# A change to a kernel

A Trainium2 kernel in Tile. Each change is traced through the code before it is run; then its result is given, and at the end why.

## The inputs

From the reference program:

~~~python
D_MODEL = 1024
BATCH = 1
SEQ = 256
DEPTH = 2
ATT_HEADS = 8
ATT_HEAD_DIM = 64
ATT_WIDTH = ATT_HEADS * ATT_HEAD_DIM
MOBA_BLOCK = 256
MOBA_TOPK = 3
MOBA_Q_CHUNK = 32
RET_HEADS = 4
RET_HEAD_DIM = 128
RET_WIDTH = RET_HEADS * RET_HEAD_DIM
RET_CHUNK = 128
ROPE_BASE = 10000.0
IN_PROJ_WIDTH = 3 * ATT_WIDTH + 4 * RET_WIDTH
D_FF = 2816
N_EXPERTS = 8
TOP_K = 2
EXPERT_D_FF = 2816
MOE_GROUP = 128
EPS = 1e-6
kernel_name = "hymba_moba_retnet_moe_adaln"
_drawn_inputs = setup_inputs
def setup_inputs(seed: int = 0) -> dict:
    key = jax.random.key(seed)
    ks = jax.random.split(key, 20)
    n_dense = (DEPTH + 1) // 2
    n_moe = DEPTH // 2
    D = D_MODEL
    def nrm(k, shape, scale):
        return jax.random.normal(k, shape, jnp.float32) * scale
    return {
        "x": nrm(ks[0], (BATCH, SEQ, D), 1.0),
        "c": nrm(ks[1], (BATCH, D), 1.0),
        "norm_mix_g": 1.0 + nrm(ks[2], (DEPTH, D), 0.05),
        "norm_ffn_g": 1.0 + nrm(ks[3], (DEPTH, D), 0.05),
        "ada_w": nrm(ks[4], (DEPTH, D, 6 * D), 0.5 * D ** -0.5),
        "ada_b": nrm(ks[5], (DEPTH, 6 * D), 0.02),
        "w_in": nrm(ks[6], (DEPTH, D, IN_PROJ_WIDTH), D ** -0.5),
        "w_out": nrm(ks[7], (DEPTH, ATT_WIDTH + RET_WIDTH, D), (ATT_WIDTH + RET_WIDTH) ** -0.5),
        "att_out_g": 1.0 + nrm(ks[8], (DEPTH, ATT_WIDTH), 0.05),
        "ret_out_g": 1.0 + nrm(ks[9], (DEPTH, RET_WIDTH), 0.05),
        "ffn_w_gate": nrm(ks[10], (n_dense, D, D_FF), D ** -0.5),
        "ffn_w_up": nrm(ks[11], (n_dense, D, D_FF), D ** -0.5),
        "ffn_w_down": nrm(ks[12], (n_dense, D_FF, D), D_FF ** -0.5),
        "router_w": nrm(ks[13], (n_moe, D, N_EXPERTS), D ** -0.5),
        "moe_w_gate": nrm(ks[14], (n_moe, N_EXPERTS, D, EXPERT_D_FF), D ** -0.5),
        "moe_w_up": nrm(ks[15], (n_moe, N_EXPERTS, D, EXPERT_D_FF), D ** -0.5),
        "moe_w_down": nrm(ks[16], (n_moe, N_EXPERTS, EXPERT_D_FF, D), EXPERT_D_FF ** -0.5),
        "final_norm_g": 1.0 + nrm(ks[17], (D,), 0.05),
    }
def setup_inputs(seed=0):
    import zlib
    import numpy as np
    out = dict(_drawn_inputs(seed))
    spreads = {}
    factors = {'ret_out_g': 3.415, 'att_out_g': 3.289, 'norm_ffn_g': 3.251}
    for name, (base, spread) in spreads.items():
        noise = np.random.default_rng([zlib.crc32(name.encode()), seed]).standard_normal(out[name].shape)
        drawn = base * np.exp(spread * noise) if base else spread * noise
        out[name] = __import__('jax').numpy.asarray(drawn.astype(out[name].dtype))
    for name, factor in factors.items():
        out[name] = (out[name] * factor).astype(out[name].dtype)
    return out
~~~

## The kernel

This version passes the check below. Parts that the changes do not touch are left out, as marked.

~~~python
import math
from contextlib import ExitStack
import numpy as np
import concourse.bass as bass
import concourse.tile as tile
from concourse import mybir
from concourse._compat import with_exitstack
F32 = mybir.dt.float32
F32R = mybir.dt.float32r
BF = mybir.dt.bfloat16
I32 = mybir.dt.int32
U32 = mybir.dt.uint32
AF = mybir.ActivationFunctionType
OP = mybir.AluOpType
AX = mybir.AxisListType
D = 1024
KD = 8
NF = 11
NE = 8
EPS = 1e-6
RAW_BUFS = 5
SH1, SC1, G1, SH2, SC2, G2 = range(6)
IN_COLS = {"q_a": 0, "k_a": 512, "v_a": 1024, "q_r": 1536, "k_r": 2048, "v_r": 2560, "g_r": 3072}
IN_ORDER = ("v_a", "v_r", "q_a", "k_a", "q_r", "k_r", "g_r")
def _interleave(pe, ada):
    out, j = [], 0
    for i, u in enumerate(pe):
        out.append(u)
        while j < len(ada) and (j + 1) * len(pe) <= (i + 1) * len(ada):
            out.append(ada[j])
            j += 1
    return out + ada[j:]
def unit_list():
    def ada(l, *vs):
        return [("ada", l, v, u) for v in vs for u in range(4)]
    def w_in(l, order=IN_ORDER):
        us = []
        for n in order:
            kind = "qk" if n in ("q_a", "k_a") else "in"
            us += [(kind, l, IN_COLS[n], h) for h in range(2)]
        return us
    def swiglu(e):
        us = [("gu", e, 0, 0), ("gu", e, 0, 1)]
        for c in range(NF):
            if c + 1 < NF:
                us += [("gu", e, c + 1, 0), ("gu", e, c + 1, 1)]
            us.append(("dn", e, c, 0))
        return us
    def w_out(l):
        return [("out", l, p, n) for p in range(2) for n in range(2)]
    us = []
    for j in range(4):
        us += [("ada0", 0, 0, j), ("ada0", 0, 1, j), ("vq", 0, 0, j)]
        if j % 2:
            us.append(("in", 0, IN_COLS["k_a"], j // 2))
    us += _interleave(w_in(0, ("v_r", "q_r", "k_r", "g_r")), ada(0, G1, SH2, SC2)) + w_out(0)
    us += _interleave(swiglu(-1), ada(0, G2) + ada(1, SH1, SC1, G1, SH2, SC2))
    us += _interleave(w_in(1), ada(1, G2)) + w_out(1)
    for e in range(NE):
        us += swiglu(e)
    return us
UNITS = unit_list()
N_MAIN = len(UNITS)
C_C, C_NMG, C_NFG, C_AG, C_RG, C_RW, C_AB = 0, 8, 24, 40, 48, 56, 120
N_COLS = 216
K_ID, K_COS, K_SIN, K_DM, K_TRI, K_IOTA, K_I8, K_FOLD = 0, 128, 384, 640, 1664, 1792, 1920, 1928
N_K = K_FOLD + 64
@with_exitstack
def tile_hymba_moba_retnet_moe_adaln(
    ctx: ExitStack,
    tc: tile.TileContext,
    x: bass.AP,
    w: bass.AP,
    ada_b: bass.AP,
    cols: bass.AP,
    final_g: bass.AP,
    kf: bass.AP,
    kb: bass.AP,
    out: bass.AP,
):
    nc = tc.nc
    V, S, PE, PL = nc.vector, nc.scalar, nc.tensor, nc.gpsimd
    cst = ctx.enter_context(tc.tile_pool(name="cst", bufs=1))
    sb = ctx.enter_context(tc.tile_pool(name="sb", bufs=1))
    pp = ctx.enter_context(tc.tile_pool(name="pp", bufs=1, space=bass.MemoryType.PSUM))
    ctx.enter_context(tc.manual_schedule())
    def big(tag, shape, dt=F32, bufs=1):
        return sb.tile(shape, dt, tag=tag, name=tag, bufs=bufs)
    def small(n, tag, bufs=2, dt=F32):
        return sb.tile([128, n], dt, tag=tag, name=tag, bufs=bufs)
    class Ring:
        def __init__(self, tiles):
            self.tiles, self.i = tiles, 0
        def __call__(self):
            t = self.tiles[self.i % len(self.tiles)]
            self.i += 1
            return t
    def pool_bank():
        return pp.tile([128, 512], F32, tag="mm", name="mm", bufs=4)
    src = {"mm": pool_bank}
    def bank(tag="mm"):
        if tag == "mm":
            return src["mm"]()
        return pp.tile([128, 512], F32, tag=tag, name=tag, bufs=1)
    raws = [cst.tile([128, 2048], F32, name=f"raw{i}") for i in range(RAW_BUFS)]
    his = [cst.tile([128, 2048], F32R, name=f"hi{i}") for i in range(3)]
    los = [cst.tile([128, 2048], F32R, name=f"lo{i}") for i in range(3)]
    acc_t, acc_done = {}, []
    class Stream:
        dma = split = part = ready = used = held = 0
        def copy(self):
            o = Stream()
            o.__dict__.update(self.__dict__)
            return o
        def load(self):
            if self.dma < N_MAIN:
                nc.sync.dma_start(raws[self.dma % RAW_BUFS], w[self.dma])
                self.dma += 1
        def can_step(self):
            if self.split >= N_MAIN:
                return False
            return UNITS[self.split][0].startswith("ada") or self.ready < self.used + 3 - self.held
        def step(self):
            u = UNITS[self.split]
            t = raws[self.split % RAW_BUFS]
            p = self.part
            last = 1
            if u[0] == "ada":
                _, l, v, q = u
                if q == 0 and p == 0:
                    acc_t[l, v] = big("acc", [128, D], F32, 2)
                    if v in (G1, G2):
                        gates[l, v] = big("gate", [128, D], F32, 2)
                        nc.scalar.dma_start(gates[l, v], bass.AP(tensor=ada_b.tensor,
                                                                 offset=ada_b.offset + (6 * l + v) * D,
                                                                 ap=[[0, 128], [1, D]]))
                mul_acc(acc_t[l, v], t[:, p * D:(p + 1) * D], 2 * q + p)
                if q == 3 and p == 1:
                    acc_done.append((l, v, self.used + 2))
            elif u[0] == "ada0":
                _, _, h, j = u
                mul_acc(acc_t[j], t[:, p * 512:(p + 1) * 512], 4 * h + p)
                last = 3
            else:
                c = slice(p * D, (p + 1) * D)
                hi, lo = his[self.ready % 3][:, c], los[self.ready % 3][:, c]
                S.activation(hi, t[:, c], AF.Copy)
                V.tensor_tensor(lo, t[:, c], hi.bitcast(F32), OP.subtract)
                self.ready += p
            self.part += 1
            if p == last:
                self.part = 0
                self.split += 1
                self.load()
        def get(self, n=1):
            self.held = 0
            while self.ready < self.used + n:
                self.step()
            us = [(his[(self.used + i) % 3], los[(self.used + i) % 3]) for i in range(n)]
            self.used += n
            self.held = n
            return us
    cur = {"st": Stream()}
    def get(n=1):
        us = cur["st"].get(n)
        return us if n > 1 else us[0]
    def pump(n=1, free=0):
        st = cur["st"]
        st.held -= free
        if n and st.ready <= st.used and st.held < 2:
            n += 1
        for _ in range(n):
            if st.can_step():
                st.step()
    def mul_acc(a, wt, k):
        if k == 0:
            V.tensor_scalar(a, wt, csilu[:, 0:1], None, op0=OP.mult)
        else:
            V.scalar_tensor_tensor(a, wt, csilu[:, k:k + 1], a, op0=OP.mult, op1=OP.add)
    xs = cst.tile([128, 2, D], F32)
    ct = cst.tile([128, N_COLS], F32)
    kt = cst.tile([128, N_K], F32)
    kbt = cst.tile([128, 256], BF)
    S.dma_start(ct, cols)
    S.dma_start(kt[:, 0:128], kf[:, 0:128])
    xr = x.rearrange("(t p) d -> p t d", p=128)
    for t in range(2):
        nc.sync.dma_start(xs[:, t], xr[:, t])
    for _ in range(RAW_BUFS):
        cur["st"].load()
    ident = kt[:, K_ID:K_ID + 128]
    cosb = kt[:, K_COS:K_COS + 256].rearrange("p (t c) -> p t c", t=2)
    sinb = kt[:, K_SIN:K_SIN + 256].rearrange("p (t c) -> p t c", t=2)
    dmask = kt[:, K_DM:K_DM + 1024].rearrange("p (h c) -> p h c", h=4)
    tri = kt[:, K_TRI:K_TRI + 128]
    iota = kt[:, K_IOTA:K_IOTA + 128]
    iota8 = kt[:, K_I8:K_I8 + 8]
    fold = kt[:, K_FOLD:K_FOLD + 64]
    identb = kbt[:, 0:128]
    cmask = kbt[:, 128:256]
    ones = cst.tile([128, 128], F32)
    PL.memset(ones, 1.0)
    mhalf = cst.tile([128, 8], F32)
    PL.memset(mhalf, -0.5)
    for p in range(2):
        a = big("acc", [128, D], F32, 2)
        for q in range(2):
            acc_t[2 * p + q] = a[:, 512 * q:512 * q + 512]
    csilu = cst.tile([128, 8], F32)
    S.activation(csilu, ct[:, C_C:C_C + 8], AF.Silu)
    gates = {}
    ab = {(l, i): cst.tile([128, 16], F32, name=f"ab{l}{i}") for l in range(2) for i in range(2)}
    def bias_cols(l, v, ps, k0, k1):
        t = ab[l, 0 if v < 3 else 1]
        b0 = C_AB + 48 * l + 8 * v
        bias = ct[:, b0 + k0:b0 + k1]
        if v in (SH1, SH2):
            V.tensor_tensor(t[:, 8 + k0:8 + k1], ps, bias, OP.add)
        else:
            g0 = (C_NMG if v == SC1 else C_NFG) + 8 * l
            V.scalar_tensor_tensor(t[:, k0:k1], ps, 1.0, bias, op0=OP.add, op1=OP.add)
            V.tensor_tensor(t[:, k0:k1], t[:, k0:k1], ct[:, g0 + k0:g0 + k1], OP.mult)
    def red_cols(l, v):
        a = acc_t[l, v]
        ps = bank()
        for k in range(KD):
            PE.matmul(ps[:, k:k + 1], a[:, k * 128:(k + 1) * 128], ones[:, 0:1], start=True, stop=True)
        bias_cols(l, v, ps[:, 0:8], 0, 8)
    def red_gate(l, v):
        a, g = acc_t[l, v], gates[l, v]
        for n in range(2):
            c = slice(n * 512, (n + 1) * 512)
            ps = bank()
            PE.matmul(ps, ones, a[:, c], start=True, stop=True)
            V.tensor_tensor(g[:, c], ps, g[:, c], OP.add)
    def flush_acc(now=False):
        while acc_done and (now or acc_done[0][2] <= cur["st"].used):
            l, v, _ = acc_done.pop(0)
            (red_gate if v in (G1, G2) else red_cols)(l, v)
            if (l, v) == (1, SC2):
                router_prep()
    def rstd(ss, n, width):
        v = small(8, "rv", 4)
        r = small(8, "rr", 4)
        V.tensor_scalar(v[:, :n], ss[:, :n], 1.0 / width, EPS, op0=OP.mult, op1=OP.add)
        PL.tensor_tensor(r[:, :n], v[:, :n], mhalf[:, :n], op=OP.pow)
        return r
    def x_rstd(t):
        ss = small(3, "ss", 4)
        for n in range(2):
            j = big("wp", [128, 512], F32, 4)
            S.activation(j, xs[:, t, n * 512:(n + 1) * 512], AF.Square, accum_out=ss[:, n:n + 1])
        V.tensor_tensor(ss[:, 2:3], ss[:, 0:1], ss[:, 1:2], OP.add)
        return rstd(ss[:, 2:3], 1, D)
    def x_scale(t, r, eng=None):
        xn = []
        for b in range(2):
            xb = big("wf", [128, 512], F32, 3)
            src_x = xs[:, t, b * 512:(b + 1) * 512]
            if eng is S:
                S.activation(xb, src_x, AF.Copy, scale=r[:, 0:1])
            else:
                V.tensor_scalar(xb, src_x, r[:, 0:1], None, op0=OP.mult)
            xn.append(xb)
        return xn
    def x_transpose(t, xn):
        bs = []
        for b in range(2):
            ps = bank(("da", "db", "dc", "dd")[2 * t + b])
            for k in range(4):
                PE.transpose(ps[:, k * 128:(k + 1) * 128], xn[b][:, k * 128:(k + 1) * 128], ident)
            bs.append(ps)
        return bs
    def split_store(hf, hi, lo):
        V.tensor_copy(hi, hf)
        V.tensor_tensor(lo, hf, hi.bitcast(F32), OP.subtract)
    def norm_affine(bs, t, key, hh, hl):
        a = ab[key]
        for b in range(2):
            hf = big("wp", [128, 4, 128], F32, 4)
            for k in range(4):
                kk = 4 * b + k
                S.activation(hf[:, k, :], bs[b][:, k * 128:(k + 1) * 128], AF.Identity,
                             bias=a[:, 8 + kk:9 + kk], scale=a[:, kk:kk + 1])
            sl = (slice(None), slice(4 * b, 4 * b + 4), slice(t * 128, (t + 1) * 128))
            split_store(hf, hh[sl], hl[sl])
    def mm3(ps, xh, xl, wh, wl, first, last):
        PE.matmul(ps, xh, wh, start=first, stop=False)
        PE.matmul(ps, xh, wl, start=False, stop=False)
        PE.matmul(ps, xl, wh, start=False, stop=last)
    def cut(u, k):
        return u[0].rearrange("p (k n) -> p k n", k=k), u[1].rearrange("p (k n) -> p k n", k=k)
    fills = []
    def tick(n=1):
        if fills:
            f = fills.pop(0)
            if f is not None:
                f()
        pump(n)
    def hT_pair(tag_h="H", tag_l="L"):
        return big(tag_h, [128, 8, 256], F32R), big(tag_l, [128, 8, 256], F32R)
    def residual(t, n, ps, g):
        c = slice(n * 512, (n + 1) * 512)
        tmp = big("wp", [128, 512], F32, 4)
        V.tensor_tensor(tmp, ps, g[:, c], OP.mult)
        V.tensor_tensor(xs[:, t, c], xs[:, t, c], tmp, OP.add)
    def mixer(l, hh, hl, begin, after):
        def tok(t, k):
            return hh[:, k, t * 128:(t + 1) * 128], hl[:, k, t * 128:(t + 1) * 128]
        def tok_unit(ps, u, half, t):
            wh, wl = cut(u, 4)
            for kk in range(4):
                k = 4 * half + kk
                xh, xl = tok(t, k)
                mm3(ps[t], xh, xl, wh[:, kk], wl[:, kk], k == 0, k == 7)
                if kk % 2:
                    tick()
        def tok_chunk(ps=None, halves=(0, 1)):
            ps = ps or [bank(), bank()]
            for half in halves:
                u = get()
                for t in range(2):
                    tok_unit(ps, u, half, t)
                flush_acc()
            return ps
        def tr_evac(dst, m0, ps, scale):
            S.activation(dst[:, m0:m0 + 2, :], ps.rearrange("p (m n) -> p m n", m=2), AF.Copy, scale=scale)
        def tr_mm(o, wh, wl, c, k, kk, skip=False):
            PE.matmul(o, wh[:, kk, c], hh[:, k, :], start=k == 0 and not skip, stop=False, skip_group_check=True)
            PE.matmul(o, wl[:, kk, c], hh[:, k, :], start=False, stop=False, skip_group_check=True)
            PE.matmul(o, wh[:, kk, c], hl[:, k, :], start=False, stop=k == 7, skip_group_check=True)
        def tr_chunk(dst, scale):
            for half in range(2):
                ps = bank()
                u = get()
                wh, wl = cut(u, 8)
                for m in range(2):
                    for k in range(8):
                        tr_mm(ps[:, m * 256:(m + 1) * 256], wh, wl, slice(m * 128, (m + 1) * 128), k, k)
                        if k % 4 == 3:
                            pump()
                tr_evac(dst, 2 * half, ps, scale)
                flush_acc()
        u1 = big("U1", [128, 2, 2, 512])
        va, oa = u1[:, 0], u1[:, 1]
        u0 = big("U0", [128, 2, 4, 256])
        qT, kT = u0[:, 0], u0[:, 1]
        def put(dst, ps, func=AF.Copy):
            for t in range(2):
                S.activation(dst[:, t], ps[t], func)
        if l == 0:
            pv = [bank("da"), bank("db")]
            pq = [bank("dc"), bank("dd")]
            pk = [bank(), bank()]
            for j in range(4):
                u = begin(j)
                wh, wl = cut(u, 2)
                for part in range(3):
                    wp = (wh, wl, wh)[part]
                    for kk in range(2):
                        k = 2 * j + kk
                        for t in range(2):
                            PE.matmul(pv[t], tok(t, k)[part // 2], wp[:, kk, 0:512],
                                      start=k == 0 and part == 0, stop=k == 7 and part == 2)
                for m in range(4):
                    for kk in range(2):
                        k = 2 * j + kk
                        tr_mm(pq[m // 2][:, (m % 2) * 256:(m % 2) * 256 + 256], wh, wl,
                              slice(512 + m * 128, 640 + m * 128), k, kk, skip=m % 2 == 1)
                if j % 2 == 0:
                    mid0(j)
                else:
                    u = get()
                    wh, wl = cut(u, 4)
                    for m in range(4):
                        for kk in range(4):
                            k = 2 * (j - 1) + kk
                            tr_mm(pk[m // 2][:, (m % 2) * 256:(m % 2) * 256 + 256], wh, wl,
                                  slice(m * 128, (m + 1) * 128), k, kk, skip=m % 2 == 1)
                        if m == 1 and kk == 3:
                            mid0(j)
            put(va, pv)
            for m in range(2):
                tr_evac(qT, 2 * m, pq[m], 0.125)
                tr_evac(kT, 2 * m, pk[m], 1.0)
            first = None
        else:
            pv, pr = [bank(), bank()], [bank(), bank()]
            us = get(3)
            for t in range(2):
                for half in range(2):
                    tok_unit(pv, us[half], half, t)
                if t == 0:
                    begin(1)
                tok_unit(pr, us[2], 0, t)
            pump(4, 3)
            put(va, pv)
            first = pr
# ... lines 399 to 403 left out
        def att_s(h):
            pb, pr = (h % 2) * 64, h // 2
            ps = bank(("da", "db")[h % 2])
            q, k = qT[pb:pb + 64, pr, :], kT[pb:pb + 64, pr, :]
            PE.matmul(ps[:, 0:128], q[:, 0:128], k[:, 0:128], start=True, stop=False, skip_group_check=True)
# ... lines 409 to 413 left out
            V.tensor_reduce(m[:, 1:2], ps[:, 128:384], AX.X, OP.max, negate=True)
            p = big("oh" if h % 2 else "fl", [128, 384], F32, 2)
            S.activation(p[:, 0:128], ps[:, 0:128], AF.Exp, bias=m[:, 0:1], accum_out=sums[:, h:h + 1])
            S.activation(p[:, 128:384], ps[:, 128:384], AF.Exp, bias=m[:, 1:2], accum_out=sums[:, 8 + h:9 + h])
            Pt[h] = p
        def att_t(h):
            ps = bank(("dc", "dd")[h % 2])
            p = Pt.pop(h)
            for b in range(3):
                PE.transpose(ps[:, b * 128:(b + 1) * 128], p[:, b * 128:(b + 1) * 128], ident)
            pT = big("fh", [128, 384], F32, 2)
            S.activation(pT, ps[:, 0:384], AF.Copy)
            TPt[h] = (ps, pT)
        def att_pv(h):
            ps, pT = TPt.pop(h)
            vs = slice(h * 64, (h + 1) * 64)
            PE.matmul(ps[:, 384:448], pT[:, 0:128], va[:, 0, vs], start=True, stop=True)
            PE.matmul(ps[:, 448:512], pT[:, 128:256], va[:, 0, vs], start=True, stop=False)
            PE.matmul(ps[:, 448:512], pT[:, 256:384], va[:, 1, vs], start=False, stop=True)
            V.reciprocal(rs[:, h:h + 9:8], sums[:, h:h + 9:8])
            for t in range(2):
                i = 8 * t + h
                S.activation(oa[:, t, vs], ps[:, 384 + 64 * t:448 + 64 * t], AF.Copy, scale=rs[:, i:i + 1])
        def att_step(i):
            def f():
                if i < 8:
                    att_s(i)
                if 0 <= i - 2 < 8:
                    att_t(i - 2)
                if 0 <= i - 3 < 8:
                    att_pv(i - 3)
            return f
        u4 = {}
        def att_norm():
            ss = small(2, "ssa", 1)
            for t in range(2):
                j = big("wp", [128, 512], F32, 4)
                S.activation(j, oa[:, t, :], AF.Square, accum_out=ss[:, t:t + 1])
            r = rstd(ss, 2, 512)
            for t in range(2):
                V.tensor_scalar(oa[:, t, :], oa[:, t, :], r[:, t:t + 1], None, op0=OP.mult)
        def head_out(srct, t, ps, hi, lo, g0):
            for k in range(4):
                PE.transpose(ps[:, k * 128:(k + 1) * 128], srct[:, t, k * 128:(k + 1) * 128], ident)
            hf = big("wp", [128, 4, 128], F32, 4)
            for k in range(4):
                S.activation(hf[:, k, :], ps[:, k * 128:(k + 1) * 128], AF.Copy, scale=ct[:, g0 + k:g0 + k + 1])
            split_store(hf, hi[:, :, t * 128:(t + 1) * 128], lo[:, :, t * 128:(t + 1) * 128])
        def att_out(t):
            def f():
                if t == 0:
                    u4["a"] = big("U4", [128, 2, 4, 256], F32R)
                o = u4["a"]
                head_out(oa, t, bank(("dc", "dd")[t]), o[:, 0], o[:, 1], C_AG + 4 * l)
            return f
        att = [att_step(i) for i in range(11)] + [att_norm, None, None, att_out(0), att_out(1)]
        def rotary(dst, ps):
            put(dst, ps)
            for t in range(2):
                d4 = dst[:, t].rearrange("p (h c) -> p h c", h=4)
                tmp = big("wp", [128, 4, 128], F32, 4)
                V.tensor_tensor(tmp[:, :, 0:64], d4[:, :, 64:128],
                                sinb[:, t, None, 0:64].to_broadcast([128, 4, 64]), OP.mult)
                V.tensor_tensor(tmp[:, :, 64:128], d4[:, :, 0:64],
                                sinb[:, t, None, 64:128].to_broadcast([128, 4, 64]), OP.mult)
                V.tensor_tensor(d4, d4, cosb[:, t, None, :].to_broadcast([128, 4, 128]), OP.mult)
                V.tensor_tensor(d4, d4, tmp, OP.add)
        rT, sT, inn = {}, {}, {}
        def ret_t(h):
            ps = bank(("da", "db")[h % 2])
            c = slice(h * 128, (h + 1) * 128)
            for i, (s, t) in enumerate(((qr, 0), (qr, 1), (kr, 0), (kr, 1))):
                PE.transpose(ps[:, i * 128:(i + 1) * 128], s[:, t, c], ident)
            r = big("wp", [128, 512], F32, 4)
            S.activation(r, ps, AF.Copy)
            rT[h] = r
        def ret_s(h):
            ps = bank(("dc", "dd")[h % 2])
            r = rT.pop(h)
            PE.matmul(ps[:, 0:256], r[:, 256:384], r[:, 0:256], start=True, stop=True)
            PE.matmul(ps[:, 256:384], r[:, 384:512], r[:, 128:256], start=True, stop=True)
            s = big("fl" if h < 2 else "wf", [128, 384], F32, 2 if h < 2 else 3)
            V.tensor_tensor(s[:, 0:256], ps[:, 0:256], dmask[:, h, :], OP.mult)
            V.tensor_tensor(s[:, 256:384], ps[:, 256:384], dmask[:, h, 0:128], OP.mult)
            sT[h] = s
        def ret_step(i):
            def f():
                if i < 4:
                    ret_t(i)
                if 0 <= i - 1 < 4:
                    ret_s(i - 1)
            return f
        def ret_inner(h):
            if h == 0:
                inn[0], inn[1] = bank("da"), bank("db")
            s = sT.pop(h)
            c = slice(h * 128, (h + 1) * 128)
            PE.matmul(inn[0][:, c], s[:, 0:128], vr[:, 0, c], start=True, stop=True)
            PE.matmul(inn[1][:, c], s[:, 128:256], vr[:, 0, c], start=True, stop=False)
            PE.matmul(inn[1][:, c], s[:, 256:384], vr[:, 1, c], start=False, stop=True)
        rr = {}
        def ret_stats():
            ss = small(8, "ssr", 1)
            for t in range(2):
                j = big("wp", [128, 512], F32, 4)
                for h in range(4):
                    c = slice(h * 128, (h + 1) * 128)
                    S.activation(j[:, c], inn[t][:, c], AF.Square, accum_out=ss[:, 4 * t + h:4 * t + h + 1])
            rr[0] = rstd(ss, 8, 128)
        def ret_mult(t):
            for h in range(4):
                c = slice(h * 128, (h + 1) * 128)
                V.scalar_tensor_tensor(orr[:, t, c], inn[t][:, c], rr[0][:, 4 * t + h:4 * t + h + 1], gr[:, t, c],
                                       op0=OP.mult, op1=OP.mult)
        def ret_out(t):
            if t == 0:
                u4["r"] = big("U0", [128, 2, 4, 256], F32R)
            o = u4["r"]
            head_out(orr, t, bank(("dc", "dd")[t]), o[:, 0], o[:, 1], C_RG + 4 * l)
        att = [None, None] + att
        if l == 0:
            fills.extend(att)
            put(vr, tok_chunk())
        else:
            put(vr, tok_chunk(first, (1,)))
            tr_chunk(qT, 0.125)
            tr_chunk(kT, 1.0)
            fills.extend(att)
        u2 = big("U2", [128, 2, 2, 512])
        qr, kr = u2[:, 0], u2[:, 1]
        orr = qr
        rotary(qr, tok_chunk())
        rotary(kr, tok_chunk())
        fills.extend(ret_step(i) for i in range(5))
        fills.extend([lambda: (ret_inner(0), ret_inner(1)), lambda: (ret_inner(2), ret_inner(3)), ret_stats])
        put(gr, tok_chunk(), AF.Silu)
        pw = {(t, n): bank() for n in range(2) for t in range(2)}
        def out_unit(t, n, o, u, first, last, f=None):
            wh, wl = cut(u, 4)
            c = slice(t * 128, (t + 1) * 128)
            for k in range(4):
                mm3(pw[t, n], o[:, 0, k, c], o[:, 1, k, c], wh[:, k], wl[:, k], first and k == 0, last and k == 3)
                if f is not None and k % 2:
                    f()
        while len(fills) > 4:
            tick()
        ua = get()
        for t in range(2):
            out_unit(t, 0, u4["a"], ua, True, False, tick)
        while fills:
            tick()
        flush_acc(True)
        ub, uc, ud = get(3)
        g = gates[l, G1]
        ret_mult(0)
        ret_mult(1)
        out_unit(0, 1, u4["a"], ub, True, False)
        ret_out(0)
        out_unit(1, 1, u4["a"], ub, True, False)
        pump(2, 1)
        ret_out(1)
        out_unit(0, 0, u4["r"], uc, False, True)
        residual(0, 0, pw[0, 0], g)
        out_unit(0, 1, u4["r"], ud, False, True)
        residual(0, 1, pw[0, 1], g)
        after(0)
        out_unit(1, 0, u4["r"], uc, False, True)
        after(1)
        pump(2, 1)
        residual(1, 0, pw[1, 0], g)
        out_unit(1, 1, u4["r"], ud, False, True)
        residual(1, 1, pw[1, 1], g)
        after(2)
        pump(2, 1)
    class Norm:
        def __init__(self, key):
            self.key, self.r, self.b, self.h = key, {}, {}, None
        def stats(self, t, eng=None):
            self.r[t] = x_scale(t, x_rstd(t), eng)
        def trans(self, t):
            self.b[t] = x_transpose(t, self.r[t])
        def affine(self, t):
            if self.h is None:
                self.h = hT_pair()
            norm_affine(self.b[t], t, self.key, *self.h)
        def after(self, i):
            if i == 0:
                self.stats(0)
            elif i == 1:
                self.trans(0)
                self.affine(0)
            else:
                self.stats(1)
        def late(self, i):
            if i == 1:
                self.trans(1)
                self.affine(1)
        def tok(self, t):
            hh, hl = self.h
            c = slice(t * 128, (t + 1) * 128)
            return hh[:, :, c], hl[:, :, c]
    def gu_pass(ps, xh, xl, u, half):
        wh, wl = cut(u, 4)
        for kk in range(4):
            k = 4 * half + kk
            mm3(ps, xh[:, k], xl[:, k], wh[:, kk], wl[:, kk], k == 0, k == 7)
            if kk % 2:
                pump()
    ring = {
        "wf": lambda: big("wf", [128, 512], F32, 3),
        "fh": lambda: big("fh", [128, 512], F32R, 2),
        "fl": lambda: big("fl", [128, 512], F32R, 2),
        "wp": lambda: big("wp", [128, 512], F32, 4),
    }
    def gu_evac(ps):
        f = ring["wf"]()
        S.activation(f[:, 0:256], ps[:, 0:256], AF.Silu)
        V.tensor_tensor(f[:, 256:512], f[:, 0:256], ps[:, 256:512], OP.mult)
        return f
    def gu_trans(fs):
        n = len(fs)
        ps = bank()
        p4 = ps[:, :256 * n].rearrange("p (k t c) -> p k t c", k=2, t=n)
        for t, f in enumerate(fs):
            for k in range(2):
                PE.transpose(p4[:, k, t, :], f[:, 256 + k * 128:384 + k * 128], ident)
        fh, fl = ring["fh"]()[:, :256 * n], ring["fl"]()[:, :256 * n]
        pv = ps[:, :256 * n]
        S.activation(fh, pv, AF.Copy)
        V.tensor_tensor(fl, pv, fh.bitcast(F32), OP.subtract)
        return fh.rearrange("p (k t c) -> p k t c", k=2, t=n), fl.rearrange("p (k t c) -> p k t c", k=2, t=n)
    def down_mm(dn, fh, fl, u, c):
        wh, wl = cut(u, 2)
        for j in range(2):
            ns = slice(j * 512, (j + 1) * 512)
            for k in range(2):
                mm3(dn[j], fh[:, k], fl[:, k], wh[:, k, ns], wl[:, k, ns], c == 0 and k == 0, c == NF - 1 and k == 1)
            pump()
    def dense_ffn(nm, after):
        dn = [[bank("da"), bank("db")], [bank("dc"), bank("dd")]]
        fs, ft = {}, {}
        def evac(c, pss):
            fs[c] = [gu_evac(ps) for ps in pss]
        def gu(c, pss, halves):
            for half in halves:
                u = get()
                for t in range(2):
                    gu_pass(pss[t], *nm.tok(t), u, half)
                    if half == 1 and c == NF - 1:
                        fs.setdefault(c, []).append(gu_evac(pss[t]))
                if half == halves[0]:
                    ft[c - 1] = gu_trans(fs.pop(c - 1))
                flush_acc()
            if c < NF - 1:
                evac(c, pss)
        def down(c, t, u):
            if t is not None and c == NF - 1:
                fh, fl = ft[c, t]
                down_mm(dn[t], fh[:, :, 0], fl[:, :, 0], u, c)
            else:
                fh, fl = ft[c]
                for tt in range(2) if t is None else (t,):
                    down_mm(dn[tt], fh[:, :, tt], fl[:, :, tt], u, c)
        us = get(3)
        p0, p1 = [bank(), bank()], [bank(), bank()]
        for t in range(2):
            for half in range(2):
                gu_pass(p0[t], *nm.tok(t), us[half], half)
            fs.setdefault(0, []).append(gu_evac(p0[t]))
            if t == 0:
                nm.late(1)
            gu_pass(p1[t], *nm.tok(t), us[2], 0)
        pump(2, 3)
        gu(1, p1, (1,))
        down(0, None, get())
        for c in range(1, NF - 2):
            gu(c + 1, [bank(), bank()], (0, 1))
            down(c, None, get())
            flush_acc()
        gu(NF - 1, [bank(), bank()], (0, 1))
        c = NF - 1
        flush_acc(True)
        u9, u10 = get(2)
        g = gates[0, G2]
        for t in range(2):
            ft[c, t] = gu_trans([fs[c][t]])
            down(c - 1, t, u9)
            if t == 1:
                pump(2, 1)
                after(1)
            down(c, t, u10)
            residual(t, 0, dn[t][0], g)
            residual(t, 1, dn[t][1], g)
            after(0 if t == 0 else 2)
    rp = {}
    def router_prep():
        a = ab[1, 1]
        rw = ct[:, C_RW:C_RW + 64].rearrange("p (k e) -> p k e", e=8)
        aw = cst.tile([128, 8, 8], F32, name="aw")
        V.tensor_tensor(aw, rw, a[:, 0:8, None].to_broadcast([128, 8, 8]), OP.mult)
        ps = bank()
        for k in range(8):
            PE.matmul(ps[:, 0:8], a[:, 8 + k:9 + k].to_broadcast([128, 128]), rw[:, k, :], start=k == 0, stop=k == 7)
        bw = cst.tile([128, 8], F32, name="bw")
        V.tensor_copy(bw, ps[:, 0:8])
        rp["aw"], rp["bw"] = aw, bw
    hh, hl = hT_pair()
    xT = big("U4", [128, 8, 256])
    hf0 = big("wp", [128, 2, 256], F32, 4)
    def ada0(j):
        st = cur["st"]
        while st.split <= UNITS.index(("ada0", 0, 1, j)):
            st.step()
    def red0(j):
        ps = bank()
        for i in range(4):
            PE.matmul(ps[:, i:i + 1], acc_t[j][:, i * 128:(i + 1) * 128], ones[:, 0:1], start=True, stop=True)
        bias_cols(0, SH1, ps[:, 0:2], 2 * j, 2 * j + 2)
        bias_cols(0, SC1, ps[:, 2:4], 2 * j, 2 * j + 2)
    def begin0(j):
        a = ab[0, 0]
        if j == 0:
# ... lines 736 to 744 left out
            red0(0)
        u = get()
        for k in range(2 * j, 2 * j + 2):
            ac, bc = a[:, k:k + 1], a[:, 8 + k:9 + k]
# ... lines 749 to 753 left out
    def mid0(j):
        if j < 3:
            ada0(j + 1)
            red0(j + 1)
        if j == 2:
            S.dma_start(kt[:, 128:N_K], kf[:, 128:N_K])
            S.dma_start(kbt, kb)
# ... lines 761 to 765 left out
    rt = cst.tile([128, 96], F32)
    lg, m8, msk = rt[:, 0:16], rt[:, 16:32], rt[:, 32:48]
    idf, wts, tw, pos = rt[:, 48:52], rt[:, 52:60], rt[:, 60:76], rt[:, 76:92]
    idx = cst.tile([128, 16], U32)
    sel = cst.tile([128, 2, 2, 8], F32)
    rmo = {}
    def moe_stats(t):
        rmo[t] = x_rstd(t)
    def moe_logits(t):
# ... lines 775 to 777 left out
        for b in range(2):
            ps = bank(("da", "db", "dc", "dd")[2 * t + b])
            for k in range(4):
                kk = 4 * b + k
                PE.transpose(ps[:, k * 128:(k + 1) * 128], xs[:, t, kk * 128:(kk + 1) * 128], ident)
            S.activation(xT[:, 4 * b:4 * b + 4, t * 128:(t + 1) * 128], ps.rearrange("p (k c) -> p k c", k=4), AF.Copy)
        ps = bank("dc" if t == 0 else "da")
        for k in range(8):
            PE.matmul(ps[:, 0:8], xT[:, k, t * 128:(t + 1) * 128], rp["aw"][:, k, :], start=k == 0, stop=k == 7)
# ... lines 787 to 794 left out
    def moe_xn(t):
        if t == 0:
            xnh[0] = big("U1", [128, 2, D], F32R)
            xnl[0] = big("U3", [128, 2, D], F32R)
        S.activation(xnh[0][:, t], xs[:, t], AF.Copy, scale=rmo[t][:, 0:1])
        V.scalar_tensor_tensor(xnl[0][:, t], xs[:, t], rmo[t][:, 0:1], xnh[0][:, t].bitcast(F32),
                               op0=OP.mult, op1=OP.subtract)
    def moe_after(i):
        if i == 0:
            moe_stats(0)
        elif i == 1:
            moe_logits(0)
        else:
            moe_stats(1)
            moe_xn(0)
# ... lines 810 to 813 left out
    ps = bank()
# ... lines 815 to 820 left out
    cnt = cst.tile([128, 1], F32)
    cnti = cst.tile([128, 9], I32)
    V.tensor_copy(cnti[:, 0:8], ps[:, 16:24])
    V.tensor_reduce(cnt, ps[:, 16:24], AX.X, OP.max)
    V.tensor_copy(cnti[:, 8:9], cnt)
    dns = [[bank("da"), bank("db")], [bank("dc"), bank("dd")]]
    src["mm"] = Ring([pool_bank() for _ in range(4)])
    ring["wf"] = Ring([big("wf", [128, 512], F32, 3) for _ in range(3)])
    ring["fh"] = Ring([big("fh", [128, 512], F32R, 2) for _ in range(2)])
# ... lines 830 to 844 left out
    for o in ohp:
        PL.tensor_copy(o[:, 0, 0:1], ones[:, 0:1])
    for t in src["mm"].tiles + dns[0] + dns[1]:
        V.memset(t[:, 0:1], 0.0)
    def onehots(p):
        o = ohp[p % 2]
        for t in range(2):
            for i in range(2):
                c = 8 * t + 2 * p + i
                V.tensor_scalar(o[:, t, i * 128:(i + 1) * 128], iota, pos[:, c:c + 1], msk[:, c:c + 1],
                                op0=OP.is_equal, op1=OP.mult)
    def gather_mm(r, k, o0, o1):
        c = slice(k * 128, (k + 1) * 128)
        PE.matmul(r, xnh[:, 0, c], o0, start=True, stop=False)
        PE.matmul(r, xnl[:, 0, c], o0, start=False, stop=False)
        PE.matmul(r, xnh[:, 1, c], o1, start=False, stop=False)
        PE.matmul(r, xnl[:, 1, c], o1, start=False, stop=True)
    def gather(p, b):
        o = ohp[p % 2]
        ps = bank()
        hh, hl = xgp[p % 2]
        hf = ring["wp"]().rearrange("p (k c) -> p k c", k=2)
        for j in range(2):
            gather_mm(ps[:, j * 256:(j + 1) * 256], 2 * b + j, o[:, 0], o[:, 1])
        for j in range(2):
            k = 2 * b + j
            S.activation(hf[:, j], ps[:, j * 256:(j + 1) * 256], AF.Identity,
                         bias=a2[:, 8 + k:9 + k], scale=a2[:, k:k + 1])
        split_store(hf, hh[:, 2 * b:2 * b + 2, :], hl[:, 2 * b:2 * b + 2, :])
    def softmax2():
        V.tensor_tensor(wts[:, 0:2], m8[:, 1:16:8], m8[:, 0:16:8], OP.subtract)
        S.activation(wts[:, 2:4], wts[:, 0:2], AF.Exp)
        V.tensor_scalar(wts[:, 4:6], wts[:, 2:4], 1.0, None, op0=OP.add)
        V.reciprocal(wts[:, 6:8], wts[:, 4:6])
        V.tensor_tensor(wts[:, 2:4], wts[:, 2:4], wts[:, 6:8], OP.mult)
        for t in range(2):
            s = slice(8 * t, 8 * t + 8)
            V.tensor_scalar(tw[:, s], sel[:, t, 0], wts[:, 6 + t:7 + t], None, op0=OP.mult)
            V.scalar_tensor_tensor(tw[:, s], sel[:, t, 1], wts[:, 2 + t:3 + t], tw[:, s],
                                   op0=OP.mult, op1=OP.add)
# ... lines 885 to 888 left out
    def y_evac(dn):
        for j in range(2):
            c = slice(j * 512, (j + 1) * 512)
            S.activation(ys[0][:, c], dn[j], AF.Copy)
            V.tensor_tensor(ys[1][:, c], dn[j], ys[0][:, c].bitcast(F32), OP.subtract)
    def slot_trans(o0, o1):
        ps = bank()
        PE.transpose(ps[:, 0:128], o0.bitcast(F32), ident)
        PE.transpose(ps[:, 128:256], o1.bitcast(F32), ident)
        S.activation(oTs, ps[:, 0:256], AF.Copy)
    def expert_slots(e):
        o = ohp[(e // 2) % 2]
        i = slice((e % 2) * 128, (e % 2) * 128 + 128)
        slot_trans(o[:, 0, i], o[:, 1, i])
    def combine(e, t, n):
        ps = bank()
        c = slice(n * 512, (n + 1) * 512)
        ts = slice(t * 128, (t + 1) * 128)
        PE.matmul(ps, oTs[:, ts], ys[0][:, c], start=True, stop=False)
        PE.matmul(ps, oTs[:, ts], ys[1][:, c], start=False, stop=True)
        i = 8 * t + e
        V.scalar_tensor_tensor(facc[:, t, c], ps, tw[:, i:i + 1], facc[:, t, c], op0=OP.mult, op1=OP.add)
    oo = ring["fl"].tiles[0][:, 256:512].rearrange("p (t c) -> p t c", t=2)
    fo = Ring([f[:, 256:512].rearrange("p (k c) -> p k c", k=2) for f in ring["fh"].tiles])
    def over_slots(e, base):
        for t in range(2):
            c = 8 * t + e
            p1 = rt[:, 92 + t:93 + t]
            V.tensor_scalar(p1, pos[:, c:c + 1], -float(base), None, op0=OP.add)
            for i in range(2):
                V.tensor_scalar(oo[:, t, i * 64:(i + 1) * 64], iota[:, 0:64], p1, msk[:, c:c + 1],
                                op0=OP.is_equal, op1=OP.mult)
    def over_gather(b):
        ps = bank()
        hf = ring["wp"]()[:, 0:256].rearrange("p (k c) -> p k c", k=4)
        for j in range(4):
            gather_mm(ps[:, j * 64:(j + 1) * 64], 4 * b + j, oo[:, 0, 0:64], oo[:, 1, 0:64])
        for j in range(4):
            k = 4 * b + j
            S.activation(hf[:, j], ps[:, j * 64:(j + 1) * 64], AF.Identity,
                         bias=a2[:, 8 + k:9 + k], scale=a2[:, k:k + 1])
        split_store(hf, xo[:, 4 * b:4 * b + 4, 0:64], xo[:, 4 * b:4 * b + 4, 64:128])
    def over_gu(ps, u, half):
        wh, wl = cut(u, 4)
        for kk in range(4):
            k = 4 * half + kk
            PE.matmul(ps, xo[:, k], wh[:, kk], start=k == 0, stop=False)
            PE.matmul(ps, xo[:, k], wl[:, kk], start=False, stop=k == 7)
    def over_evac(ps):
        f = ring["wp"]()
        S.activation(f, ps, AF.Copy)
        return f
    def over_trans(f):
        ps = bank()
        for i in range(4):
            PE.matmul(ps[:, i * 64:(i + 1) * 64], f[:, i * 128:(i + 1) * 128], fold, start=True, stop=True)
        s = ring["wf"]()
        S.activation(s[:, 0:128], ps[:, 0:128], AF.Silu)
        V.tensor_tensor(s[:, 128:256], s[:, 0:128], ps[:, 128:256], OP.mult)
        f2 = fo()
        split_store(s[:, 128:256].rearrange("p (k c) -> p k c", k=2), f2[:, :, 0:64], f2[:, :, 64:128])
        return f2
    def over_down(dn, f2, u, c):
        wh, wl = cut(u, 2)
        for j in range(2):
            ns = slice(j * 512, (j + 1) * 512)
            for k in range(2):
                PE.matmul(dn[j], f2[:, k], wh[:, k, ns], start=c == 0 and k == 0, stop=False)
                PE.matmul(dn[j], f2[:, k], wl[:, k, ns], start=False, stop=c == NF - 1 and k == 1)
    def expert(e, over):
# ... lines 959 to 968 left out
        if e % 2 == 1 and e < NE - 1:
            p = e // 2 + 1
            fills.extend([] if over else [None] * 8)
            fills.append(lambda: onehots(p))
            for b in range(4):
# ... lines 974 to 980 left out
        def gu(c):
            ps = bank()
            po = bank() if over else None
            for half in range(2):
                u = get()
                gu_pass(ps, xh, xl, u, half)
                if half == 0 and c - 1 in fs:
                    ft[c - 1] = gu_trans([fs.pop(c - 1)])
                if over:
                    over_gu(po, u, half)
                    if half == 0 and c - 1 in os:
                        ot[c - 1] = over_trans(os.pop(c - 1))
                else:
                    tick(0)
            fs[c] = gu_evac(ps)
# ... lines 996 to 998 left out
        for c in range(NF):
# ... lines 1000 to 1003 left out
            if c in os:
                ot[c] = over_trans(os.pop(c))
            u = get()
            fh, fl = ft.pop(c)
            down_mm(dn, fh[:, :, 0], fl[:, :, 0], u, c)
# ... lines 1009 to 1042 left out
            def raw(kind, c, h):
                i = UNITS.index((kind, e, c, h), first)
                t = raws[n_raw[0] % RAW_BUFS]
                j = n_raw[0] % 3
                n_raw[0] += 1
                nc.sync.dma_start(t, w[i])
                S.activation(his[j], t, AF.Copy)
                V.tensor_tensor(los[j], t, his[j].bitcast(F32), OP.subtract)
                return his[j], los[j]
# ... lines 1052 to 1063 left out
    S.dma_start(fg, bass.AP(tensor=final_g.tensor, offset=final_g.offset, ap=[[0, 128], [1, D]]))
    g = gates[1, G2]
    xo2 = big("L", [128, 2, D])
    for t in range(2):
# ... lines 1068 to 1074 left out
def pack_weights(inputs):
    ada, w_in, w_out = inputs["ada_w"], inputs["w_in"], inputs["w_out"]
    res = np.empty((len(UNITS), 128, 2048), np.float32)
    for i, (kind, a, b, c) in enumerate(UNITS):
        if kind == "ada":
            blk = ada[a, 256 * c:256 * c + 256, b * D:(b + 1) * D].reshape(2, 128, D)
        elif kind == "ada0":
            rows = slice(512 * b, 512 * b + 512)
            d = res[i].reshape(128, 4, 2, 256)
            for j, v in enumerate((SH1, SC1)):
                c0 = v * D + 256 * c
                d[:, :, j] = ada[0, rows, c0:c0 + 256].reshape(4, 128, 256).transpose(1, 0, 2)
            continue
        elif kind == "vq":
            rows = slice(256 * c, 256 * c + 256)
            d = res[i].reshape(128, 2, 2, 512)
            for j, n in enumerate(("v_a", "q_a")):
                d[:, :, j] = w_in[a, rows, IN_COLS[n]:IN_COLS[n] + 512].reshape(2, 128, 512).transpose(1, 0, 2)
            continue
        elif kind == "in":
            blk = w_in[a, 512 * c:512 * c + 512, b:b + 512].reshape(4, 128, 512)
        elif kind == "qk":
            blk = w_in[a, :, b + 256 * c:b + 256 * c + 256].reshape(8, 128, 256)
        elif kind == "out":
            blk = w_out[a, 512 * b:512 * b + 512, 512 * c:512 * c + 512].reshape(4, 128, 512)
        else:
            if a < 0:
                wg, wu, wd = (inputs["ffn_w_" + n][0] for n in ("gate", "up", "down"))
            else:
                wg, wu, wd = (inputs["moe_w_" + n][0, a] for n in ("gate", "up", "down"))
            if kind == "gu":
# ... lines 1106 to 1114 left out
def pack_cols(inputs):
    res = np.empty((128, N_COLS), np.float32)
    def put(c, a):
        res[:, c:c + a.size // 128] = a.reshape(-1, 128).T
    put(C_C, inputs["c"])
    put(C_NMG, inputs["norm_mix_g"])
    put(C_NFG, inputs["norm_ffn_g"])
    put(C_AG, inputs["att_out_g"])
    put(C_RG, inputs["ret_out_g"])
    put(C_AB, inputs["ada_b"])
    res[:, C_RW:C_RW + 64] = inputs["router_w"][0].reshape(8, 128, 8).transpose(1, 0, 2).reshape(128, 64)
    return res
# ... lines 1127 to 1151 left out
def kernel(**inputs):
# ... lines 1153 to 1166 left out
    args = [nc.dram_tensor(n, a.shape, mybir.dt.from_np(a.dtype), kind="ExternalInput").ap()
            for n, a in arrays.items()]
    args.append(nc.dram_tensor("out_0_dram", (256, D), F32, kind="ExternalOutput").ap())
# ... lines 1170 to 1174 left out
~~~

## The check

Each version is built for the chip and then run in the instruction-level simulator with its race detector on. The run must end, and the outputs must be finite and agree with the reference within bounds. A version can fail by a data race, a semaphore race, a deadlock, NaN or inf, wrong values, a read of memory that it has not written, or a refusal by the build. The simulator fills memory that was never written with NaN and refuses most reads of bytes that still belong to an earlier tile. Tile gives a tile its slot at its first write; tiles of one tag take their slots in the order in which the code first writes them, while other ready work may be reordered; a deadlock over slots is found when the kernel is built. The race detector takes semaphore waits and drains, with what follows from them, as order. Queue order serves between TensorE's matmuls and transposes, except in the row-tile case below; on another engine it does not order a compute instruction's write after an earlier compute instruction's read, whatever the distance. It also counts as data races, when nothing orders them, two engines on one PSUM bank and 32-partition quadrant, reads included; two matmuls from different row tiles of one tiling mode into one bank and quadrant; and two Pool instructions in which different Q7 cores both read or both write the same 16 partitions, the cores being counted from each operand's start partition. A wait on an engine's compute instruction covers its earlier compute instructions. Most reads of SBUF or PSUM bytes last written under another tensor's name are refused, padding included.

## Change 1, to the kernel above

~~~diff
--- before.py
+++ after.py
@@ -53,7 +53,9 @@
         us += [("ada0", 0, 0, j), ("ada0", 0, 1, j), ("vq", 0, 0, j)]
         if j % 2:
             us.append(("in", 0, IN_COLS["k_a"], j // 2))
-    us += _interleave(w_in(0, ("v_r", "q_r", "k_r", "g_r")), ada(0, G1, SH2, SC2)) + w_out(0)
+    us += _interleave(w_in(0, ("v_r", "q_r", "k_r", "g_r")), ada(0, G1, SH2))
+    a, wo = ada(0, SC2), w_out(0)
+    us += wo[:1] + a[:2] + wo[1:2] + a[2:] + wo[2:]
     us += _interleave(swiglu(-1), ada(0, G2) + ada(1, SH1, SC1, G1, SH2, SC2))
     us += _interleave(w_in(1), ada(1, G2)) + w_out(1)
     for e in range(NE):
@@ -220,23 +222,23 @@
             g0 = (C_NMG if v == SC1 else C_NFG) + 8 * l
             V.scalar_tensor_tensor(t[:, k0:k1], ps, 1.0, bias, op0=OP.add, op1=OP.add)
             V.tensor_tensor(t[:, k0:k1], t[:, k0:k1], ct[:, g0 + k0:g0 + k1], OP.mult)
-    def red_cols(l, v):
+    def red_cols(l, v, tag="mm"):
         a = acc_t[l, v]
-        ps = bank()
+        ps = bank(tag)
         for k in range(KD):
             PE.matmul(ps[:, k:k + 1], a[:, k * 128:(k + 1) * 128], ones[:, 0:1], start=True, stop=True)
         bias_cols(l, v, ps[:, 0:8], 0, 8)
-    def red_gate(l, v):
+    def red_gate(l, v, tag="mm"):
         a, g = acc_t[l, v], gates[l, v]
         for n in range(2):
             c = slice(n * 512, (n + 1) * 512)
-            ps = bank()
+            ps = bank(tag)
             PE.matmul(ps, ones, a[:, c], start=True, stop=True)
             V.tensor_tensor(g[:, c], ps, g[:, c], OP.add)
-    def flush_acc(now=False):
+    def flush_acc(now=False, tag="mm"):
         while acc_done and (now or acc_done[0][2] <= cur["st"].used):
             l, v, _ = acc_done.pop(0)
-            (red_gate if v in (G1, G2) else red_cols)(l, v)
+            (red_gate if v in (G1, G2) else red_cols)(l, v, tag)
             if (l, v) == (1, SC2):
                 router_prep()
     def rstd(ss, n, width):
@@ -563,15 +565,16 @@
         while fills:
             tick()
         flush_acc(True)
-        ub, uc, ud = get(3)
+        ub = get()
         g = gates[l, G1]
         ret_mult(0)
         ret_mult(1)
         out_unit(0, 1, u4["a"], ub, True, False)
         ret_out(0)
         out_unit(1, 1, u4["a"], ub, True, False)
-        pump(2, 1)
+        uc, ud = get(2)
         ret_out(1)
+        flush_acc(True, "db")
         out_unit(0, 0, u4["r"], uc, False, True)
         residual(0, 0, pw[0, 0], g)
         out_unit(0, 1, u4["r"], ud, False, True)
~~~

### Trace

1. The diff, hunk by hunk.
 - `unit_list`: the layer 0 interleave now carries only G1 and SH2. The four SC2 units move among the `out` units, giving out(0,0), SC2 u0, u1, out(0,1), SC2 u2, u3, out(1,0), out(1,1). This touches the weight stream, `raws`, the `his`/`los` rings, and the order of writes to the tag `acc` (2 slots).
 - `red_cols`, `red_gate`, `flush_acc`: a `tag` argument picks the PSUM tag, with default `mm`.
 - `mixer` tail, both layers: `get(3)` becomes `get()` and a later `get(2)`, one `pump(2, 1)` goes, and `flush_acc(True, "db")` is added after `ret_out(1)`.

2. Do the units still match their consumers? `w_out(0)` lists (p,n) = (0,0), (0,1), (1,0), (1,1). `wo[:1]`, `wo[1:2]` and `wo[2:]` keep that order. The code takes `ua` for n=0 with `u4["a"]`, `ub` for n=1 with `u4["a"]`, then `uc` and `ud` with `u4["r"]`, so they match. The unit count is unchanged: 8 + 4 ada units against 12 before. The printed part of `pack_weights` walks `UNITS` and builds each block from its own tuple, so the new order is packed too. Some of its lines are left out, but the `ada` and `out` branches are printed.

3. Interleave by hand. There are 8 PE units and 8 ada units, so `(j + 1) * 8 <= (i + 1) * 8` puts one ada after each: v_r0 G1u0, v_r1 G1u1, q_r0 G1u2, q_r1 G1u3, k_r0 SH2u0, k_r1 SH2u1, g_r0 SH2u2, g_r1 SH2u3. Counting units that raise `ready`: vq and k_a make 6, v_r 7 and 8, q_r 9 and 10, k_r 11 and 12, g_r 13 and 14, out 15 to 18.

4. Can an `acc` slot be wanted before its holder is read? The first two holders are the ada0 tiles, then G1, SH2, SC2.
 - G1 starts after v_r0, as before, and SH2 starts after k_r0, later than the old list had it. The ada0 readers are `red0(0)` to `red0(3)`, the last in `mid0(2)`. Reaching `ready` 11 needs `used - held` of at least 8 by pumping, beyond layer 0's first six units.
 - SC2 takes G1's slot. Its first step follows out(0,0), whose step by `can_step` needs 14 < `used + 3 - held`, so `used` is at least 13 with `held` 1. By `get` it comes later still.
 - G1u3 lies before k_r0, so `get` for unit 11 forces it with `used` at most 10, and its threshold `self.used + 2` is at most 12. `tok_chunk` calls `flush_acc()` after the unit that makes `used` 12, before the `get` for unit 13. The G1 matmuls are therefore emitted before SC2's first write.
 - The next holder, layer 0's G2, takes SH2's slot. It starts only after two `gu` units, at `ready` 20, so `used` is at least 17, after both flushes.

5. Is SH2 read in time, and on which bank? `get()` for `ua` needs `ready` 15, past SH2u3. SH2 is thus on `acc_done` at `flush_acc(True)` at the latest, using `mm`. At that point only `pw[0, 0]` and `pw[1, 0]` have been written; `pw[0, 1]` and `pw[1, 1]` get slots at their first writes below. `put(gr, ...)` has already emitted its readers of the two `g_r` banks. A temporary bank fits the four slots.

6. Could the second flush find SC2 incomplete? `uc, ud = get(2)` runs `step` until `ready` is 18, and out(1,0) lies behind SC2 u2 and u3, so `q == 3 and p == 1` has appended it. If pumps during `ua` finished SC2 early, the first flush takes it on `mm` with two `pw` banks open, and the second finds nothing. Both paths produce `ab[0, 1]` columns 0:8 before `after(1)` runs `affine(0)`. `bias_cols` for SH2 writes columns 8:16, a disjoint range.

7. At the second flush all four `mm` slots hold `pw`, open until `residual`. Does `db` avoid the wait? The `db` holder is `inn[1]`. Its readers are `ret_stats`, a fill drained earlier, and `ret_mult(1)`, emitted above. `ret_out` uses `dc` and `dd`. The next `db` tile is in `x_transpose(0)`, called from `after(1)`, after `bias_cols` has read `ps`. No reader of an older `db` tile comes after the new tile's first write.

8. Is the `db` content legal? Eight fp32 matmuls each write one column with `start=True`. As the Trainium skill's PSUM page says, `first_mm` clears bits and not data over the bank, and nothing here accumulates further, so earlier columns survive. VectorE reads only `ps[:, 0:8]`, all written, with one PSUM input per instruction (`bias` and `ct` are SBUF). Tile orders the PE write, the VectorE read and the next tile, so the two engines do not meet on the bank.

9. The `his`/`los` ring, with zero-based ready index modulo 3: `ua` is 14, slot 2; `ub` 15, slot 0; `uc` 16, slot 1; `ud` 17, slot 2.
 - The `get()` for `ub` clears `held` and writes at most slot 0 there, whose previous user g_r0 has been consumed.
 - `get(2)` again sets `held` to 0 and stops at `ready` 18, touching slots 1 and 2. `ua` in slot 2 had its matmuls emitted, so the overwrite waits on them.
 - Between `ub = get()` and `get(2)` nothing pumps.

10. Held counts after the removed `pump(2, 1)`: formerly 3, 2, 1, 0; now `get(2)` gives 2, then 1, then 0. The first remaining pump follows the last use of `uc`. With `held` 1 and `used` 18, `can_step` keeps `ready` at 20 or below, so it writes only in slots 0 and 1, while `ud` in slot 2 is kept. The final pump follows the last use of `ud`.

11. Layer 1 runs the same tail. With 14 PE units and 4 ada units, `ada(1, G2)` ends after the last of the 14, ahead of out(1,·). It is complete by the `get` for `ua` at the latest, and `red_gate` runs on `mm` by the first flush at the latest, so the second flush is empty. `router_prep`, which takes `mm` regardless of tag, is tied to (1, SC2), flushed in the dense phase.

12. A cycle through queues: `get(2)` adds VectorE `mul_acc` work and ScalarE copies between the `ub` matmuls and `ret_out(1)`. They wait on `raws` loads, on matmuls already emitted, and on the slots of step 4. Each wait points to earlier emitted work, which closes a cycle.

13. Weighing: no fault was found on any path traced. The riskiest new access is the SC2 column sum in bank `db` while four `pw` banks are open; `ret_mult(1)`, emitted before the flush, is the last read of `inn[1]` and closes it. The `acc` slot passing from G1 to SC2 is next, closed by the `flush_acc()` in `tok_chunk` at `used` 12. The forecast is that the version passes.

Verdict before the run: it passes the check (chance of passing: 91 in 100).

### Result

The version passed the check.

## Why change 1 passed

A near version deadlocked:

~~~text
DeadlockException: Deadlock detected!
Tile mm_1259 (needed by I-1260, InstMatmult from kernel.py::229) is waiting for a slot of tag 'mm' (without tag= or offset=, a tile's tag is its name) of pool 'pp' (bufs=4); all of that tag's slots are held by mm_1155, mm_1156, mm_1157, mm_1158.
If the tiles on a line above must be live at the same time, raise bufs= for their tag or give some of them another tag.
  line 1173, in kernel: with tile.TileContext(nc) as tc:
~~~

From that version to this one:

~~~diff
--- before.py
+++ after.py
@@ -223,21 +223,21 @@
             V.scalar_tensor_tensor(t[:, k0:k1], ps, 1.0, bias, op0=OP.add, op1=OP.add)
             V.tensor_tensor(t[:, k0:k1], t[:, k0:k1], ct[:, g0 + k0:g0 + k1], OP.mult)
-    def red_cols(l, v):
+    def red_cols(l, v, tag="mm"):
         a = acc_t[l, v]
-        ps = bank()
+        ps = bank(tag)
         for k in range(KD):
             PE.matmul(ps[:, k:k + 1], a[:, k * 128:(k + 1) * 128], ones[:, 0:1], start=True, stop=True)
         bias_cols(l, v, ps[:, 0:8], 0, 8)
-    def red_gate(l, v):
+    def red_gate(l, v, tag="mm"):
         a, g = acc_t[l, v], gates[l, v]
         for n in range(2):
             c = slice(n * 512, (n + 1) * 512)
-            ps = bank()
+            ps = bank(tag)
             PE.matmul(ps, ones, a[:, c], start=True, stop=True)
             V.tensor_tensor(g[:, c], ps, g[:, c], OP.add)
-    def flush_acc(now=False):
+    def flush_acc(now=False, tag="mm"):
         while acc_done and (now or acc_done[0][2] <= cur["st"].used):
             l, v, _ = acc_done.pop(0)
-            (red_gate if v in (G1, G2) else red_cols)(l, v)
+            (red_gate if v in (G1, G2) else red_cols)(l, v, tag)
             if (l, v) == (1, SC2):
                 router_prep()
@@ -574,6 +574,6 @@
         out_unit(1, 1, u4["a"], ub, True, False)
         uc, ud = get(2)
-        flush_acc(True)
         ret_out(1)
+        flush_acc(True, "db")
         out_unit(0, 0, u4["r"], uc, False, True)
         residual(0, 0, pw[0, 0], g)
~~~

The riskiest place is the second flush in the `mixer` tail of layer 0. By then `out_unit(0, 1, ...)` and `out_unit(1, 1, ...)` have written the last two `pw` tiles, so all four slots of tag `mm` hold open sums, which only the later `residual` calls read. In the list order SC2 u2 and u3 stand before `out(1,0)`, so `uc, ud = get(2)` must complete SC2, and its column sum is taken there.

`flush_acc(True, "db")` passes the tag down to `ps = bank(tag)` and puts that sum in another bank. The last reader of the older `db` tile, `inn[1]`, is `ret_mult(1)`, emitted earlier. The next `db` tile comes only in `after(1)`.

The near version called `flush_acc(True)` there, with `ps = bank()`. Its message has `mm_1259` waiting while `mm_1155` to `mm_1158` hold every slot. By count from the hunk header, the waiting matmul is the one in `red_cols`; the holders are likely the four `pw` tiles. Their release needs matmuls emitted after the waiting one. Moving the call past `ret_out(1)` does not matter, since `ret_out(1)` uses `dd`.

The deciding rule comes from the message and the order of emission: a tile needing a slot cannot be placed when the holders are all live and their release needs instructions that `manual_schedule` keeps behind the waiting one. It is a build-time rule, so no program reached a chip.

The trace in hindsight. The forecast was right. Step 7 decided it: four open `pw` tiles fill `mm`, and `db` is free after `ret_mult(1)`. Step 4 closes the other real risk, `acc` slots: G1's threshold of at most 12 is met before SC2's first write, which needs `used` of at least 13. The counts recompute: 8 and 8 units interleaved, `ready` 15 to 18 for `out`, slots 2, 0, 1, 2, and `ready` 20 for G2. One step is false as worded: step 12 ends with "which closes a cycle", but waits that all point to earlier emitted work close no cycle, and the passing build agrees. The conclusions of the other steps hold.

Step 6 left open which flush takes SC2. The near version's deadlock in `red_cols` with all four slots held settles it: likely SC2, at the second flush. Step 2 leaned on `pack_weights`, partly left out, but its `ada` and `out` branches are printed.

To carry over. When a reduction is moved later in a phase, count the PSUM tiles of its tag still open at the new place; if they fill the slots and their release needs work emitted after the reduction, give it a place where a slot is free, raise `bufs=` if banks are left, or give it another tag whose last reader is already emitted.
